# A change to a kernel

A Trainium2 kernel in raw Bass. Each change is traced through the code before it is run; then its result is given, and at the end why.

## The inputs

From the reference program:

~~~python
D_MODEL = 1024
BATCH = 1
SEQ = 512
DEPTH = 2
DEC_BATCH = 8
DEC_SEQ = 4
PAST_LEN = 2048
PAGE_SIZE = 128
F32 = jnp.float32
BRANCH_WIDTH = D_MODEL // 2
N_BRANCH = 4
A_HEAD_DIM = 64
A_HEADS = BRANCH_WIDTH // A_HEAD_DIM
A_KV_HEADS = A_HEADS // 2
IDX_HEADS = 8
IDX_DIM = 64
TOPK_MAX = 256
Q_BLOCK = 128
R_HEADS = 4
R_DK = BRANCH_WIDTH // R_HEADS
R_DV = BRANCH_WIDTH // R_HEADS
R_CHUNK = 128
ROPE_BASE = 10000.0
H_HEADS = 4
H_DK = 128
H_DV = BRANCH_WIDTH // H_HEADS
H_CHUNK = 64
MIN_FORGET = 1e-30
M_HEAD_DIM = 64
M_HEADS = BRANCH_WIDTH // M_HEAD_DIM
M_INNER = M_HEADS * M_HEAD_DIM
M_GROUPS = 2
M_STATE = 128
M_CONV = 4
M_CHUNK = 128
M_CONV_DIM = M_INNER + 2 * M_GROUPS * M_STATE
D_FF = -(-8 * D_MODEL // (3 * 256)) * 256
RMS_EPS = 1e-6
GN_EPS = 1e-6
MASK_VALUE = -1e30
SPLIT_POINTS = tuple(sum(SPLIT_SIZES[:i + 1]) for i in range(len(SPLIT_SIZES) - 1))
D_IN = sum(SPLIT_SIZES)
kernel_name = 'hybrid_dsa_retnet_hgrn2_mamba2_step'
~~~

The reference program's inputs, by name, type and shape:

~~~text
x_prompt: float32 [1, 512, 1024]
x_sample: float32 [8, 4, 1024]
cache_k: float32 [2, 160, 128, 4, 64]
cache_v: float32 [2, 160, 128, 4, 64]
cache_kidx: float32 [2, 160, 128, 64]
state_ret: float32 [2, 8, 4, 128, 128]
state_hgrn: float32 [2, 8, 4, 128, 128]
state_ssm: float32 [2, 8, 8, 64, 128]
state_conv: float32 [2, 8, 3, 1024]
page_table: int32 [8, 16]
norm1_g: float32 [2, 1024]
w_in: float32 [2, 1024, 11344]
q_norm_g: float32 [2, 64]
k_norm_g: float32 [2, 64]
lb_param: float32 [2, 512]
hgrn_norm_g: float32 [2, 128]
A_log: float32 [2, 8]
dt_bias: float32 [2, 8]
D_skip: float32 [2, 8]
conv_w: float32 [2, 4, 1024]
conv_b: float32 [2, 1024]
ssm_norm_g: float32 [2, 512]
w_branch: float32 [2, 4, 512, 1024]
w_out: float32 [2, 1024, 1024]
norm2_g: float32 [2, 1024]
w_gu: float32 [2, 1024, 5632]
w_down: float32 [2, 2816, 1024]
~~~

## The kernel

This version passes the check below. Parts that the changes do not touch are left out, as marked.

~~~python
from contextlib import ExitStack
import numpy as np
import concourse.bass as bass
from concourse import mybir
ALU = mybir.AluOpType
ACT = mybir.ActivationFunctionType
F32 = mybir.dt.float32
I32 = mybir.dt.int32
AX = mybir.AxisListType.X
P = 128
DM = 1024
SEQ = 512
DEPTH = 2
NB = 8
# ... lines 15 to 17 left out
T = SEQ + NS
# ... lines 19 to 22 left out
KC = DM // P
DFF = 2816
FC = DFF // P
# ... lines 26 to 30 left out
A_Q, A_K, A_V, A_IQ, A_IK, A_IW = 0, 512, 768, 1024, 1536, 1600
# ... lines 32 to 42 left out
AN = 17840
def constants():
# ... lines 45 to 61 left out
    sums, masks = [], [np.eye(P)]
    for lv in range(7):
        w = 1 << lv
        block = i // (2 * w)
        right = (i // w) % 2 == 1
# ... lines 67 to 93 left out
    put("eps", np.full((P, 1), EPS))
    rep = np.zeros((NS, 2, 4, 8, TS))
    for b in range(NB):
        for tq in range(TS):
            rep[b * TS + tq, b // 4, b % 4, :, tq] = 1
    put("rep", rep)
    r = np.arange(P)
    wsel = np.zeros((P, 2, NB, TS))
    for g in range(2):
        wsel[r, g, 4 * g + r // 32, r % TS] = 1
    put("wsel", wsel)
    put("sum4", r[:, None] % NS == t[None])
    put("block", r[:, None] % 32)
    put("hsel", (r[:, None] // TS) % 8 == np.arange(8)[None])
# ... lines 108 to 114 stand in the diff
    with es:
        sems, stage_sems, stage_stack = {}, {}, [None]
        def S(name):
            if name in LAYER_SEMS:
                if name not in sems:
                    sems[name] = es.enter_context(nc.semaphore(name))
                return sems[name]
            if name not in stage_sems:
                stage_sems[name] = stage_stack[0].enter_context(nc.semaphore(name))
            return stage_sems[name]
        def part(run, *args):
            with ExitStack() as stack:
                stage_stack[0] = stack
                run(*args)
                with nc.Block() as block:
                    @block.sync
                    def _(sp):
                        for sem in stage_sems.values():
                            sp.sem_clear(sem)
# ... lines 134 to 141 left out
        xT_ = sb("xT", KC * T)
        hT_ = sb("hT", KC * T)
        brT_ = sb("branchT", 16 * T)
# ... lines 145 to 149 left out
        stage = sb("stage", 4 * 512)
        arena = sb("arena", AN)
        spill = nc.dram_tensor("spill", [9, T, 512], F32).ap()
        spill_x = nc.dram_tensor("spill_x", [DM, T], F32).ap()
        spill_q = nc.dram_tensor("spill_q", [512, T], F32).ap()
        spill_dt = nc.dram_tensor("spill_dt", [T, 8], F32).ap()
        saved_x = nc.dram_tensor("saved_x", [DM, T], F32).ap().rearrange("(c p) t -> p c t", p=P)
        ps = [es.enter_context(nc.psum_tensor(f"ps{i}", [P, 512], F32)) for i in range(8)]
        xT = xT_[:, :].rearrange("p (c t) -> p c t", c=KC)
        hT = hT_[:, :].rearrange("p (c t) -> p c t", c=KC)
        brT = brT_[:, :].rearrange("p (c t) -> p c t", c=16)
        slot = [ring_[:, i * 4096:(i + 1) * 4096] for i in range(2)]
        def K(name):
            return cst[:, C[name][0]:C[name][0] + C[name][1]]
        ident, ones, tri, after = K("ident"), K("ones"), K("tri"), K("after")
        eps = K("eps")
        sg = arena[:, AN - 4 * T:AN].rearrange("p (c t) -> p c t", c=4)
# ... lines 167 to 170 left out
        class Arena:
            def __init__(self, t, at=0, end=None):
                self.t, self.at, self.end = t, at, end
            def take(self, *dims):
                n = int(np.prod(dims))
                a = self.t[:, self.at:self.at + n]
                self.at += n
                assert self.end is None or self.at <= self.end, self.at
                if len(dims) == 1:
                    return a
                names = "abcd"[:len(dims)]
                return a.rearrange(f"p ({' '.join(names)}) -> p {' '.join(names)}",
                                   **{x: d for x, d in zip(names, dims)})
# ... lines 184 to 190 left out
        class Chain:
            def __init__(self, name):
                self.sem, self.n = S(name), 0
            def link(self, eng, ins):
                ins.then_inc(self.sem, 1)
                self.n += 1
                eng.wait_ge(self.sem, self.n)
        vch, ach = Chain("dve_step"), Chain("act_step")
        jobs = [("aq", A_Q, 512), ("akv", A_K, 512), ("iq", A_IQ, 512), ("ikiw", A_IK, 72)]
        jobs += [(f"r{i}", R_Q + 512 * i, 512) for i in range(3)] + [("c2", C_Q + 1024, 512), ("r3", R_Q + 1536, 512)]
        jobs += [("c0", C_Q, 512), ("c3", C_Q + 1536, 512), ("z", M_Z, 512), ("c1", C_Q + 512, 512)]
        jobs += [("xbc0", M_X, 512), ("xbc1", M_X + 512, 512), ("dt", M_DT, 8)]
        for n in range(4):
            for db in range(2):
                if n == 0 and db == 0:
                    jobs += [("gate00", GATES, 512)]
                n2, d2 = n + db, 1 - db
                if n2 < 4:
                    jobs += [(f"gate{n2}{d2}", GATES + n2 * DM + d2 * 512, 512)]
# ... lines 210 to 226 stand in the diff
                lay = bass.ds(l, 1)
                if name[:2] == "wb":
                    src = inp["w_branch"][lay, at[0]].rearrange("o (c p) n -> p (o c) n", p=P)[:, :, at[1] * 512:at[1] * 512 + 512]
                    sp.dma_start(dst[:, 0:4, :], src).then_inc(S(f"weights_in{j % 2}"), 16)
                elif name[:2] == "wo":
                    src = inp["w_out"][lay].rearrange("o (c p) n -> p (o c) n", p=P)[:, :, at * 512:at * 512 + 512]
                    sp.dma_start(dst, src).then_inc(S(f"weights_in{j % 2}"), 16)
                elif name[:2] == "gu":
                    src = inp["w_gu"][lay].rearrange("o (c p) (u n) -> p u (o c) n", p=P, u=2)
                    for u in range(2):
# ... lines 237 to 244 stand in the diff
                    sp.dma_start(dst[:, :, 0:w], src).then_inc(S(f"weights_in{j % 2}"), 16)
            issued[0] = max(issued[0], upto)
        def arrived(pe, j):
            n = sum(32 if jobs[i][0][:2] == "gu" else 16 for i in range(j % 2, j + 1, 2))
            pe.wait_ge(S(f"weights_in{j % 2}"), n)
        tiles = [(tt * P, P) for tt in range(NT)] + [(SEQ, NS)]
        kpe, kact = [0], [0]
# ... lines 252 to 263 stand in the diff
                table += [(name, True, tt, 0, KC, "act") for tt in range(5)]
            END[name] = len(table)
        starts = [0]
        for row in table:
            starts.append(starts[-1] + row[4])
        def spilled_by(name, w):
            n = sum(2 if row[0] == "c1" else 1 for row in table[:END[name]] if row[0] not in ("aq", "akv", "iq", "ikiw"))
            return 16 * len(range(w, n, 4))
        def in_strips(k):
            name, natural, at, _, _, _ = table[k]
            return natural and at == NT and jobs[J[name]][2] == 512
        def taken_by(k):
            return "taken_" + table[k][5], sum(1 for row in table[:k + 1] if row[5] == table[k][5])
        def product(pe, k, c):
            name, natural, at, half, kn, _ = table[k]
            j = J[name]
            if c == 0:
                if k == 0 or table[k - 1][0] != name:
                    arrived(pe, j)
                    if name == "wo0":
                        pe.wait_ge(S("merged"), 48)
                if k >= 2:
                    sem, n = taken_by(k - 2)
# ... lines 287 to 294 stand in the diff
                w = jobs[j][2]
                if in_strips(k):
                    for x in range(4):
                        mm = pe.matmul(bank[x * NS:x * NS + NS, 0:P], hT[:, c, t0:t0 + m], slot3(j)[:, c, x * P:x * P + P],
                                       start=(c == 0), stop=(c == kn - 1))
                else:
                    mm = pe.matmul(bank[0:m, 0:w], hT[:, c, t0:t0 + m], slot3(j)[:, c, 0:w], start=(c == 0), stop=(c == kn - 1))
            else:
                if name[:2] == "wb":
                    src = brT[:, 4 * jobs[j][1][0] + c, half * HALF:half * HALF + HALF]
                elif name[:2] == "wo":
                    src = mg[:, c, half * HALF:half * HALF + HALF]
                else:
                    src = hT[:, c, half * HALF:half * HALF + HALF]
                mm = pe.matmul(bank[:, 0:HALF], slot3(j)[:, c, at:at + P], src, start=(c == 0), stop=(c == kn - 1))
            if c == kn - 1:
                mm.then_inc(S("proj_ready"), 1)
        keep_at, spills = {}, [0]
        def take_act(act, k):
# ... lines 314 to 316 left out
            act.wait_ge(S("proj_ready"), k + 1)
            bank = ps[6 + k % 2]
# ... lines 319 to 324 left out
            elif name == "akv" and in_strips(k):
                for x in range(4):
                    dst = keep_at["kn" if x < 2 else "vn"][0:m, at, x % 2 * P:x % 2 * P + P]
# ... lines 328 to 330 left out
            elif name == "akv":
                act.activation(keep_at["kn"][0:m, at, :], bank[0:m, 0:256], ACT.Copy)
                ins = act.activation(keep_at["vn"][0:m, at, :], bank[0:m, 256:512], ACT.Copy)
            elif name == "iq":
                ins = act.activation(keep_at["iqT"][:, at // P, t], bank[:, 0:HALF], ACT.Copy)
            elif name == "ikiw":
                for u in range(2):
                    act.activation(keep_at["ikd"][0:m, at, u, :], bank[0:m, 0:64], ACT.Copy)
                ins = act.activation(keep_at["iwn"][0:m, at, :], bank[0:m, 64:72], ACT.Copy, scale=8 ** -0.5)
            elif name[:4] == "gate":
                dst = gates[int(name[5])]
                if name == "gate01" and at == 0 and half == 0:
                    act.wait_ge(S("x_saved"), 16)
                ins = act.activation(dst[:, at // P, t], bank[:, 0:HALF], ACT.Copy)
                if at == 3 * P and half == 1:
                    ach.link(act, ins)
                    ins = act.activation(dst, dst, ACT.Sigmoid)
# ... lines 348 to 355 stand in the diff
                    act.wait_ge(S(f"spilled{i}"), 16 * n)
                st = stage[:, i * 512:i * 512 + 512]
                if name[:3] == "xbc":
                    c = 4 * int(name[3]) + at // P
                    ins = act.activation(st[:, 0:HALF], bank[:, 0:HALF], ACT.Copy)
                    dst, src = (spill_x[c * P:c * P + P, t], st[:, 0:HALF])
                elif name == "c0":
                    ins = act.activation(st[:, 0:HALF], bank[:, 0:HALF], ACT.Silu)
                    dst, src = (spill_q[at:at + P, t], st[:, 0:HALF])
                elif name == "dt":
                    ins = act.activation(st[0:m, 0:8], bank[0:m, 0:8], ACT.Copy)
                    dst, src = (spill_dt[t0:t0 + m, :], st[0:m, 0:8])
                else:
                    row = 8 if name == "z" else int(name[1]) + (4 if name[0] == "c" else 0)
                    fn = ACT.Silu if name in ("r3", "c3", "z") else ACT.Sigmoid if name == "c1" else ACT.Copy
                    if in_strips(k):
                        ins = act.activation(st[:, 0:P], bank[:, 0:P], fn)
                        dst, src = (spill[row, t0:t0 + m, :].rearrange("t (x n) -> x t n", x=4), st[:, 0:P])
                    else:
                        ins = act.activation(st[0:m, :], bank[0:m, :], fn)
                        dst, src = (spill[row, t0:t0 + m, :], st[0:m, :])
# ... lines 377 to 389 left out
                ins.then_inc(S("taken_act"), 1)
                act.wait_ge(S("taken_act"), taken_by(k)[1])
                act.dma_start(dst, src).then_inc(S(f"spilled{i}"), 16)
# ... lines 393 to 395 left out
            ins.then_inc(S("taken_act"), 1)
        merges = [0]
        def take_dve(dve, k):
# ... lines 399 to 401 left out
            dve.wait_ge(S("proj_ready"), k + 1)
            bank = ps[6 + k % 2]
            t = slice(half * HALF, half * HALF + HALF)
            if name[:2] == "wb":
                n, db = jobs[J[name]][1]
                dve.wait_ge(S("taken_act"), taken_by(END[f"gate{n}{db}"] - 1)[1])
                gate = gates[db][:, at // P, t]
                dst = mg[:, db * 4 + at // P, t]
                if n == 0:
                    dve.tensor_tensor(dst, bank[:, 0:HALF], gate, ALU.mult).then_inc(S("taken_dve"), 1)
                else:
                    tm = merge_tmp[:, k % 2, :]
                    dve.tensor_tensor(tm, bank[:, 0:HALF], gate, ALU.mult).then_inc(S("taken_dve"), 1)
                    dve.wait_ge(S("taken_dve"), taken_by(k)[1])
                    dve.tensor_tensor(dst, dst, tm, ALU.add).then_inc(S("merged"), 1)
                    merges[0] += 1
                    dve.wait_ge(S("merged"), merges[0])
            elif name[:2] == "wo":
                dst = xT[:, jobs[J[name]][1] * 4 + at // P, t]
                if name == "wo0" and at == 0 and half == 0:
                    dve.wait_ge(S("x_left_back"), 16)
# ... lines 423 to 435 stand in the diff
                    k = max(i for i in range(len(table)) if starts[i] <= x)
                    product(eng, k, x - starts[k])
                done["pe"] = max(done["pe"], upto)
                return
            k = max(i for i in range(len(table)) if starts[i] < max(upto, 1))
# ... lines 441 to 450 stand in the diff
            done[who] = max(done[who], upto)
        def finish_to(who, eng, name):
            if who == "pe":
                fill_to("pe", eng, starts[END[name]])
            else:
                take_to(who, eng, END[name])
        class Share:
            def __init__(self, last, weights):
                self.a = {w: starts_at[0] for w in ("pe", "act", "dve")}
                self.a0, self.b = starts_at[0], starts[END[last]]
                self.cum = np.cumsum(weights) / np.sum(weights)
                self.p = {"pe": 0, "act": 0, "dve": 0}
                self.last = last
                starts_at[0] = self.b
            def point(self, who, eng):
# ... lines 466 to 472 left out
        def prologue():
            ar = Arena(arena, 0, AN)
            xnat = ar.take(5, DM)
            with nc.Block() as block:
                @block.sync
                def _(sp):
                    sp.dma_start(cst[:, :], inp["consts"]).then_inc(S("consts_in"), 16)
                    sp.dma_start(xnat[:, 0:4, :], inp["x_prompt"].rearrange("o (t p) d -> p (o t) d", p=P)).then_inc(S("x_in"), 16)
                    sp.dma_start(xnat[0:NS, 4, :], inp["x_sample"].rearrange("b t d -> (b t) d")).then_inc(S("x_in"), 16)
                    with nc.allow_non_contiguous_dma(reason="page numbers, four pages to a chunk"):
                        for pg in range(4):
                            src = inp["page_table"].rearrange("(o b) (c g) -> g o (b c)", o=1, g=4)[pg]
                            sp.dma_start(rows_at[pg * 32:pg * 32 + 32, :], src.broadcast_to([32, NB * 4])).then_inc(S("pages_in"), 16)
                    sp.dma_start(lbt[:, :], inp["lb_param"].rearrange("(o l) n -> o (l n)", o=1).broadcast_to([P, 2 * 512])).then_inc(S("lb_in"), 16)
                    sp.wait_ge(S("x_in"), 32)
                @block.tensor
                def _(pe):
                    pe.wait_ge(S("consts_in"), 16)
                    pe.wait_ge(S("x_in"), 32)
                    for c in range(KC):
                        if c >= 2:
                            pe.wait_ge(S("x_taken"), c - 1)
                        for tt, (t0, m) in enumerate(tiles):
                            dst = ps[c % 2][:, t0:t0 + m] if m == P else ps[2 + c % 2][:, 0:m]
# ... lines 497 to 499 left out
                def _(act):
                    for c in range(KC):
                        act.wait_ge(S("x_turned"), c + 1)
                        act.activation(xT[:, c, 0:SEQ], ps[c % 2][:, :], ACT.Copy)
                        act.activation(xT[:, c, SEQ:T], ps[2 + c % 2][:, 0:NS], ACT.Copy).then_inc(S("x_taken"), 1)
# ... lines 505 to 507 left out
                def _(dve):
# ... lines 509 to 516 left out
                    dve.tensor_tensor(l1, l1, tmp, ALU.subtract).then_inc(S("lb_shifted"), 1)
# ... lines 518 to 526 left out
        with nc.Block() as block:
            @block.sync
            def _(sp):
                sp.sem_clear(S("dve_step"))
        vch.n = 0
        rstd = brT_[:, 0:T]
        def rms_dve(dve, gain, with_params, l):
            for c in range(KC):
                dve.tensor_tensor(hT[:, c, :], xT[:, c, :], xT[:, c, :], ALU.mult).then_inc(S("sq_ready"), 1)
# ... lines 536 to 540 left out
            for c in range(KC):
                dve.scalar_tensor_tensor(hT[:, c, :], xT[:, c, :], gain[:, c:c + 1], rstd, ALU.mult, ALU.mult).then_inc(S("h_ready"), 1)
# ... lines 543 to 554 left out
        def load_params(sp, l):
            lay = bass.ds(l, 1)
            def col(name):
# ... lines 558 to 561 left out
            with nc.allow_non_contiguous_dma(reason="small columns of parameters"):
                sp.dma_start(g1, col("norm1_g")).then_inc(S("params_in"), 16)
                sp.dma_start(g2, col("norm2_g")).then_inc(S("params_in"), 16)
                sp.dma_start(cb, col("conv_b")).then_inc(S("params_in"), 16)
                for j in range(4):
                    sp.dma_start(cw[:, j, :], inp["conv_w"][lay, j].rearrange("o (c p) -> p (o c)", p=P)).then_inc(S("params_in"), 16)
            for dst, name in ((gq, "q_norm_g"), (gk, "k_norm_g"), (ghg, "hgrn_norm_g"), (dtb, "dt_bias"),
                              (alog, "A_log"), (dskip, "D_skip"), (gssm, "ssm_norm_g")):
                sp.dma_start(dst, row(name)).then_inc(S("params_in"), 16)
        def stage_a(l):
            lay = bass.ds(l, 1)
# ... lines 573 to 582 left out
            kn = ar.take(5, 256)
# ... lines 584 to 588 left out
            with nc.Block() as block:
                @block.sync
                def _(sp):
                    stream(sp, 1, l)
                    load_params(sp, l)
                    sp.dma_start(saved_x, xT).then_inc(S("x_saved"), 16)
# ... lines 595 to 617 left out
            with nc.Block() as block:
                @block.vector
                def _(dve):
                    for a, nh, ss, g, sem in ((qn, 8, ssq, gq, "q"), (kn, 4, ssk, gk, "k")):
                        a2 = a.rearrange("p t (h d) -> p (t h) d", d=64)
                        t2 = tmp.rearrange("p t n -> p (t n)")[:, 0:5 * nh * 64].rearrange("p (g d) -> p g d", d=64)
                        vch.link(dve, dve.tensor_tensor(t2, a2, a2, ALU.mult))
                        dve.tensor_reduce(ss, t2, AX, ALU.add).then_inc(S("qk_sq"), 1)
                        dve.wait_ge(S("qk_rstd"), 1 if sem == "q" else 2)
                        vch.link(dve, dve.tensor_tensor(a2, a2, bc(ss, 2, 64), ALU.mult))
                        dve.tensor_tensor(a2, a2, bc(g, 1, 5 * nh), ALU.mult).then_inc(S(sem + "_normed"), 1)
# ... lines 629 to 633 left out
                def _(act):
# ... lines 635 to 639 left out
                    for g in range(10):
                        act.wait_ge(S("a_turned"), g + 1)
                        if g < 9:
                            dst = qT[:, g] if g < 4 else k2T[:, g - 4] if g < 8 else ikT
# ... lines 644 to 651 left out
                def _(pe):
# ... lines 653 to 655 left out
                    for g in range(10):
# ... lines 657 to 666 left out
                        for i, (t0, m) in enumerate(tiles):
                            if g < 4:
                                src = qn[0:m, i, g * P:g * P + P]
                            elif g < 8:
                                src = kdup[0:m, i, g - 4].rearrange("p u d -> p (u d)")
                            else:
                                src = ikd[0:m, i].rearrange("p u d -> p (u d)")
                            dst = ps[g % 2][:, t0:t0 + m] if m == P else ps[2 + g % 2][:, 0:m]
# ... lines 675 to 679 left out
                def _(sp):
# ... lines 681 to 683 left out
                    sp.dma_start(rows("k_prompt"), kn[:, 0:4, :]).then_inc(S("a_stored"), 16)
                    sp.dma_start(rows("v_prompt"), vn[:, 0:4, :]).then_inc(S("a_stored"), 16)
                    sp.dma_start(out["kidx_prompt"][lay].rearrange("o b (t p) d -> p (o b t) d", p=P), ikd[:, 0:4, 0, :]).then_inc(S("a_stored"), 16)
                    sp.dma_start(out["k_sample"][lay].rearrange("o b t h d -> (o b t) (h d)"), kn[0:NS, 4, :]).then_inc(S("a_stored"), 16)
                    sp.dma_start(out["v_sample"][lay].rearrange("o b t h d -> (o b t) (h d)"), vn[0:NS, 4, :]).then_inc(S("a_stored"), 16)
                    sp.dma_start(out["kidx_sample"][lay].rearrange("o b t d -> (o b t) d"), ikd[0:NS, 4, 0, :]).then_inc(S("a_stored"), 16)
# ... lines 690 to 698 left out
            weights = []
# ... lines 700 to 831 left out
        def topk(dve, score, work, bias, m8, k):
# ... lines 833 to 835 left out
            for r in range(k // 8):
                src = score if r == 0 else work
# ... lines 838 to 841 left out
        def stage_a_sample(l, idx_at, keep, vn, kTs, iwn, qT, ikT, iqT):
# ... lines 843 to 866 left out
            def gather(pool, dst, name, b, c, sem):
                src = inp[name].rearrange("l n (k x) g d -> (l n k) (x g d)" if name != "cache_kidx" else "l n (k x) d -> (l n k) (x d)", x=4)
                at = bass.IndirectOffsetOnAxis(ap=rows_at[:, b * 4 + c:b * 4 + c + 1], axis=0)
                pool.indirect_dma_start(dst, None, src, at, bounds_check=n_rows - 1).then_inc(S(sem), 16)
# ... lines 871 to 876 left out
            with nc.Block() as block:
# ... lines 878 to 909 left out
                def _(pe):
# ... lines 911 to 913 left out
                    def turn_kidx(s):
# ... lines 915 to 918 left out
                        for x in range(2):
                            for y in range(2):
                                src = kx[:, s % 4, x, 2 * y:2 * y + 2].rearrange("p z d -> p (z d)")
# ... lines 922 to 1082 left out
                def _(dve):
# ... lines 1084 to 1113 left out
                    for g in range(2):
                        for c in range(5):
# ... lines 1116 to 1118 left out
                            dst, add = St[:, g, c * 512:c * 512 + w], ps[4 + u % 2][:, 0:w]
                            if c < 4:
                                dst, add = dst.rearrange("r (x p) -> r x p", x=4), add.rearrange("r (p x) -> r x p", x=4)
                            dve.tensor_tensor(dst, dst, add, ALU.add).then_inc(S("bias_added"), 1)
# ... lines 1123 to 1130 left out
                    for h in range(8):
                        r, j, g2 = (h % 2) * 64, h // 4, (h // 2) % 2
                        src = ps[0][g2 * 64:g2 * 64 + 64, :].rearrange("p (j b h t) -> p j b h t", j=2, b=NB, h=8)[:, j, :, h, :]
                        dve.tensor_copy(brT[r:r + 64, h // 2, SEQ:T].rearrange("p (b t) -> p b t", b=NB), src)
        GAMMA = [1.0 - 2.0 ** (-5 - h) for h in range(4)]
        def stage_retention(l):
            lay = bass.ds(l, 1)
# ... lines 1138 to 1142 left out
            t1, t2 = ar.take(512), ar.take(512)
# ... lines 1144 to 1152 left out
            with nc.Block() as block:
# ... lines 1154 to 1312 left out
                def _(sp):
# ... lines 1314 to 1330 left out
                    sp.dma_start(xT[:, 0:4, :], spill_q.rearrange("(c p) t -> p c t", p=P)).then_inc(S("q_in"), 16)
                    sp.wait_ge(S("b_prompt_state"), 1)
                    sp.dma_start(out["ret_prompt"][lay].rearrange("o b h d e -> d (o b h) e"), Sp).then_inc(S("ret_stored"), 16)
                    stream(sp, job0 + 4, l)
                    sp.wait_ge(S("b_state_new"), 8)
                    sp.dma_start(out["ret_sample"][lay].rearrange("o b h d e -> d (o b h) e"), S0.rearrange("p b h e -> p (b h) e")).then_inc(S("ret_stored"), 16)
        def stage_hgrn(l):
            lay = bass.ds(l, 1)
# ... lines 1339 to 1372 left out
            with nc.Block() as block:
# ... lines 1374 to 1391 left out
                def _(pe):
# ... lines 1393 to 1411 left out
                    def products(i, hp):
# ... lines 1413 to 1417 left out
                        for hh in range(2):
                            h = 2 * hp + hh
                            x = E[hp][:, hh]
                            for s in range(6):
                                bank = ps[1] if s < 4 else ps[2]
                                at = s % 4 * P + h * NS
                                for mb in range(4):
                                    c = slice(mb * 32, mb * 32 + 32)
                                    left = kT[:, h, c] if s < 2 else x[:, s, c]
                                    right = qT[:, h, t0 + mb * 32:t0 + mb * 32 + 32] if s == 0 else x[:, s, c]
# ... lines 1428 to 1432 left out
                    def outputs(i):
                        pe.wait_ge(S("c_A"), i + 1)
                        if i:
                            pe.wait_ge(S("c_y"), i)
                        for h in range(4):
                            o = ps[3][:, h * P:h * P + P]
                            mm = pe.matmul(o, A[:, h, :], v(i)[:, h * P:h * P + P], start=True, stop=(i == 0))
                            if i:
                                mm = pe.matmul(o, QD[:, h, :], Sp[:, h, :], start=False, stop=True)
                        mm.then_inc(S("c_out"), 1)
                        pe.wait_ge(S("c_kd"), i + 1)
                        for h in range(4):
                            mm = pe.matmul(ps[1][:, h * P:h * P + P], kd[i % 2][:, h * P:h * P + P], v(i)[:, h * P:h * P + P])
                        mm.then_inc(S("c_state"), 1)
# ... lines 1447 to 1489 left out
                    for s in range(3):
                        for h in range(4):
                            left = Ez[:, h, 2] if s == 2 else kTs[:, h]
                            right = Ez[:, h, s] if s else qT[:, h, SEQ:T]
# ... lines 1494 to 1744 left out
                def _(sp):
                    last = J["wb11"]
                    for i in range(1, 4):
# ... lines 1748 to 1750 left out
                        if i == 1:
                            sp.wait_ge(S("ret_stored"), 32)
                            for b in range(0, NB, 2):
                                sp.dma_start(S0[:, b:b + 2].rearrange("p b h e -> p (b h) e"),
                                             inp["state_hgrn"][lay, b:b + 2].rearrange("o b h d e -> d (o b h) e")).then_inc(S("c_state_in"), 16)
# ... lines 1756 to 1765 left out
                    sp.dma_start(out["hgrn_prompt"][lay].rearrange("o b h d e -> d (o b h) e"), Sp).then_inc(S("hgrn_stored"), 16)
                    stream(sp, last + 3, l)
        def stage_ssm(l):
            lay = bass.ds(l, 1)
# ... lines 1770 to 1785 left out
            with nc.Block() as block:
# ... lines 1787 to 1819 left out
                def _(act):
# ... lines 1821 to 1830 left out
                    for c in range(8):
# ... lines 1832 to 1835 left out
                        act.activation(xc[:, c, SEQ:T], accs[:, c % 2, :], ACT.Silu).then_inc(S("conv_taken"), 1)
# ... lines 1837 to 1861 left out
                def _(sp):
                    for w in range(4):
                        sp.wait_ge(S(f"spilled{w}"), spilled_by("dt", w))
                    sp.dma_start(xT[:, 0:4, :], saved_x[:, 0:4, :]).then_inc(S("x_left_back"), 16)
                    sp.dma_start(cst_in[0:24, :], inp["state_conv"][lay].rearrange("o b j n -> (o b j) n")).then_inc(S("conv_in"), 16)
# ... lines 1867 to 1874 left out
                    sp.dma_start(out["hgrn_sample"][lay].rearrange("o b h d e -> d (o b h) e"), S0).then_inc(S("hgrn_stored"), 16)
                    stream(sp, J["wb21"] + 1, l)
                    sp.wait_ge(S("conv_state_ready"), 1)
                    sp.dma_start(out["conv_prompt"][lay].rearrange("o b j n -> (o b j) n"), cp[0:3, :]).then_inc(S("conv_stored"), 16)
                    sp.dma_start(out["conv_sample"][lay].rearrange("o b j n -> (o b j) n"), cs[0:24, :]).then_inc(S("conv_stored"), 16)
# ... lines 1880 to 1894 left out
            def load_state(sp):
                for b in range(0, NB, 2):
                    sp.dma_start(h0[:, b:b + 2].rearrange("p b q s -> p (b q) s"),
                                 inp["state_ssm"][lay, b:b + 2].rearrange("o b (q x) p s -> (x p) (o b q) s", x=2)).then_inc(S("ssm_in"), 16)
            share = Share("wb21", [1, 4] + [2, 2, 2, 2, 1] * 5)
            job0 = J["wb21"] - 1
            with nc.Block() as block:
                @block.sync
                def _(sp):
# ... lines 1904 to 1913 left out
                    sp.dma_start(out["ssm_sample"][lay].rearrange("o b (q x) p s -> (x p) (o b q) s", x=2), h0.rearrange("p b q s -> p (b q) s")).then_inc(S("ssm_stored"), 16)
                    sp.wait_ge(S("ssm_prompt_ready"), 1)
                    sp.dma_start(out["ssm_prompt"][lay].rearrange("o b (q x) p s -> (x p) (o b q) s", x=2), hp.rearrange("p (q s) -> p q s", q=4)).then_inc(S("ssm_stored"), 16)
# ... lines 1917 to 2119 left out
        def stage_merge(l):
            with nc.Block() as block:
                @block.sync
                def _(sp):
                    stream(sp, J["wo0"] + 1, l)
                    sp.wait_ge(S("taken_dve"), taken_by(END["wb31"] - 1)[1])
                    sp.dma_start(xT[:, 4:8, :], saved_x[:, 4:8, :]).then_inc(S("x_back"), 16)
                    stream(sp, J["wo1"] + 3, l)
                    sp.wait_ge(S("ssm_stored"), 32)
                @block.tensor
                def _(pe):
                    finish_to("pe", pe, "wo1")
                @block.scalar
                def _(act):
                    finish_to("act", act, "wo1")
                @block.vector
# ... lines 2136 to 2144 stand in the diff
                    stream(sp, len(jobs), l)
# ... lines 2146 to 2183 stand in the diff
            part(stage_hgrn, l)
            part(stage_ssm, l)
            part(stage_merge, l)
            part(stage_ff, l)
            with nc.Block() as block:
                @block.sync
                def _(sp):
                    for name in LAYER_SEMS:
                        sp.sem_clear(S(name))
        def epilogue():
            ar = Arena(arena, 0, AN)
            yn = ar.take(5, DM)
            with nc.Block() as block:
# ... lines 2197 to 2227 left out
def build(nc, arrays):
    inp = {n: nc.dram_tensor(f"in_{n}", a.shape, mybir.dt.from_np(a.dtype), kind="ExternalInput").ap() for n, a in arrays.items()}
# ... lines 2230 to 2240 left out
~~~

## The check

Each version is built for the chip and then run in the instruction-level simulator with its race detector on. The run must end, and the outputs must be finite and agree with the reference within bounds. A version can fail by a data race, a semaphore race, a deadlock, NaN or inf, wrong values, a read of memory that it has not written, or a refusal by the build. The simulator fills memory that was never written with NaN and refuses most reads of bytes that still belong to an earlier tile. The race detector takes semaphore waits and drains, with what follows from them, as order. Queue order serves between TensorE's matmuls and transposes, except in the row-tile case below; on another engine it does not order a compute instruction's write after an earlier compute instruction's read, whatever the distance. It also counts as data races, when nothing orders them, two engines on one PSUM bank and 32-partition quadrant, reads included; two matmuls from different row tiles of one tiling mode into one bank and quadrant; and two Pool instructions in which different Q7 cores both read or both write the same 16 partitions, the cores being counted from each operand's start partition. A wait on an engine's compute instruction covers its earlier compute instructions. Most reads of SBUF or PSUM bytes last written under another tensor's name are refused, padding included.

## Change 1, to the kernel above

~~~diff
--- before.py
+++ after.py
@@ -108,7 +108,7 @@
     return c.astype(np.float32)
 HALF = T // 2
 LN_EXP = "natural_log_exp_and_others"
-LAYER_SEMS = ("proj_ready", "taken_act", "taken_dve", "weights_in0", "weights_in1", "down_job_done", "dve_step", "act_step",
+LAYER_SEMS = ("proj_ready", "taken_act", "taken_dve", "weights_in0", "weights_in1", "dve_step", "act_step",
               "merged", "spilled0", "spilled1", "spilled2", "spilled3", "h_ready", "next_tile_in", "ret_stored", "hgrn_stored", "ssm_stored", "x_saved", "x_back", "x_left_back", "q_in")
 def trunk(nc, inp, out):
     es = ExitStack()
@@ -210,17 +210,20 @@
                 jobs += [(f"wb{n}{db}", (n, db), 512)]
         jobs += [(f"wo{db}", db, 512) for db in range(2)]
         jobs += [(f"gu{i}", i, 512) for i in range(11)]
-        jobs += [(f"dn{db}{r}", (db, r), 512) for db in range(2) for r in range(3)]
+        jobs += [(f"dn{m}", m, 256) for m in range(8)]
         J = {name: i for i, (name, _, _) in enumerate(jobs)}
         issued = [0]
+        ff_order = [None]
         def slot3(j):
             return slot[j % 2].rearrange("p (c n) -> p c n", c=KC)
         def stream(sp, upto, l):
             for j in range(issued[0], min(upto, len(jobs))):
                 name, at, w = jobs[j]
                 if j >= 2:
-                    if jobs[j - 2][0][:2] == "dn":
-                        sp.wait_ge(S("down_job_done"), j - 2 - J["dn00"] + 1)
+                    before = jobs[j - 2][0]
+                    if before[:2] in ("gu", "dn"):
+                        pair = 22 + int(before[2:]) if before[:2] == "dn" else 2 * int(before[2:]) + 1
+                        sp.wait_ge(S("product_done"), ff_order[0][pair, 4])
                     else:
                         sp.wait_ge(S("proj_ready"), END[jobs[j - 2][0]])
                 dst = slot3(j)
@@ -237,8 +240,9 @@
                         sp.dma_start(dst[:, :, u * 256:u * 256 + 256],
                                      src[:, u, :, at * 256:at * 256 + 256]).then_inc(S(f"weights_in{j % 2}"), 16)
                 elif name[:2] == "dn":
-                    n = min(8, FC - 8 * at[1])
-                    src = inp["w_down"][lay].rearrange("o (c p) n -> p (o c) n", p=P)[:, at[1] * 8:at[1] * 8 + n, at[0] * 512:at[0] * 512 + 512]
+                    c, n = (0, 12) if at < 4 else (12, 10)
+                    src = inp["w_down"][lay].rearrange("o (c p) n -> p (o c) n", p=P)[:, c:c + n, at % 4 * 256:at % 4 * 256 + 256]
+                    dst = slot[j % 2].rearrange("p (c n) -> p c n", n=256)
                     sp.dma_start(dst[:, 0:n, :], src).then_inc(S(f"weights_in{j % 2}"), 16)
                 else:
                     src = inp["w_in"][lay].rearrange("o (c p) n -> p (o c) n", p=P)[:, :, at:at + w]
@@ -252,12 +256,9 @@
         table = []
         END = {}
         for name, _, _ in jobs:
-            if name[:2] == "dn":
+            if name[:2] in ("gu", "dn"):
                 continue
-            if name[:2] == "gu":
-                for col in (0, 256, 128, 384):
-                    table += [(name, False, col, half, KC, "dve" if col >= 256 else "act") for half in range(2)]
-            elif name[:2] in ("ga", "wb", "wo", "iq", "xb", "c0"):
+            if name[:2] in ("ga", "wb", "wo", "iq", "xb", "c0"):
                 by = "dve" if name[:2] in ("wb", "wo") else "act"
                 table += [(name, False, dc * P, half, 4 if name[:2] == "wb" else KC, by) for dc in range(4) for half in range(2)]
             else:
@@ -287,8 +288,6 @@
                     pe.wait_ge(S(sem), n)
             if k == 0:
                 pe.wait_ge(S("h_ready"), c + 1)
-            if name == "gu0" and table[k - 1][0] != name:
-                pe.wait_ge(S("h_ready"), KC + c + 1)
             bank = ps[6 + k % 2]
             if natural:
                 t0, m = tiles[at]
@@ -348,8 +347,6 @@
                     ins.then_inc(S("taken_act"), 1)
                     act.preload_act_table_set(LN_EXP)
                     return
-            elif name[:2] == "gu":
-                ins = act.activation(sg[:, at // P, t], bank[:, 0:HALF], ACT.Silu)
             else:
                 i, n = spills[0] % 4, spills[0] // 4
                 if n:
@@ -423,13 +420,7 @@
                 if name == "wo1" and at == 0 and half == 0:
                     dve.wait_ge(S("x_back"), 16)
                 dve.tensor_tensor(dst, dst, bank[:, 0:HALF], ALU.add).then_inc(S("taken_dve"), 1)
-            else:
-                gate = k - 2
-                dve.wait_ge(S("taken_act"), taken_by(gate)[1])
-                n = 2 * jobs[J[name]][1] + (at - 256) // P
-                dve.tensor_tensor(ff_ref[0][:, n, t], bank[:, 0:HALF], sg[:, (at - 256) // P, t], ALU.mult).then_inc(S("taken_dve"), 1)
         done = {"pe": 0, "act": 0, "dve": 0}
-        ff_ref = [None]
         def fill_to(who, eng, upto):
             if who == "pe":
                 for x in range(done["pe"], upto):
@@ -441,10 +432,9 @@
             take_to(who, eng, k - 1)
         def take_to(who, eng, upto):
             for k in range(done[who], upto):
-                if who == "act" and (table[k][0][:4] == "gate" or table[k][0][:2] == "gu") and table[k][5] == "act":
+                if who == "act" and table[k][0][:4] == "gate" and table[k][5] == "act":
                     last = [i for i in range(k) if table[i][5] == "dve" and
-                            (table[k][0][:4] == "gate" and table[i][0][3:] == table[k][0][5:] or
-                             table[k][0][:2] == "gu" and (table[i][0][:2] == "wo" or table[i][2] - 256 == table[k][2]))]
+                            table[i][0][3:] == table[k][0][5:]]
                     if last:
                         eng.wait_ge(S("taken_dve"), taken_by(last[-1])[1])
                 (take_act if who == "act" else take_dve)(eng, k)
@@ -2136,9 +2126,58 @@
                 def _(dve):
                     finish_to("dve", dve, "wo1")
         def stage_ff(l):
-            ar = Arena(arena, 0, AN - 4 * T)
-            ff = ar.take(FC, T)
-            ff_ref[0] = ff
+            ff = Arena(arena, 0, AN - 4 * T).take(FC, T)
+            ff_end = FC * T
+            rest = Arena(arena, ff_end, AN - 4 * T)
+            br = Arena(brT_, T, 16 * T)
+            t_gu = br.take(3, 4, HALF)
+            t_dn = [br.take(3, 6, HALF), Arena(hT_, 0, KC * T).take(3, 5, HALF)]
+            s_gu = [Arena(arena, ff_end, AN - 4 * T).take(3, 4, P), Arena(stage, 0, 4 * 512).take(3, 4, P)]
+            s_dn = [rest.take(3, 6, P), Arena(brT_, T, 16 * T).take(3, 6, P)]
+            part_of = [[sg[:, u + 2 * b, h * HALF:h * HALF + HALF] for u in range(2) for h in range(2)] for b in range(2)]
+            lo, hi = slice(0, HALF), slice(HALF, T)
+            n_gu, n_dn = 22, 8
+            seven = (1, 6, 2, 7, 5, 3, 4)
+            event = {1: 0, 6: 1, 2: 2, 7: 3, 5: 4, 3: 5, 4: 6}
+            order, free, bank_of, freed_by = {}, [(0, 0)] * 8, {}, {}
+            def place(n, p):
+                order[n, p] = len(order) + 1
+                b = min(range(8), key=lambda i: free[i])
+                bank_of[n, p], freed_by[n, p] = b, free[b]
+                free[b] = (6 * n + event[p], n + 1 if p == 1 else 0)
+            for first, count in ((0, n_gu), (n_gu, 4), (n_gu + 4, 4)):
+                u = 0
+                if first <= n_gu:
+                    for n, p in [(0, 1), (0, 2), (1, 1), (1, 2)] + [(n, p) for n in range(2) for p in (6, 7, 5, 3, 4)]:
+                        place(first + n, p)
+                    u = 2
+                for n in range(first + u, first + count):
+                    for p in seven:
+                        place(n, p)
+            ff_order[0] = order
+            def bank(n, p):
+                return ps[bank_of[n, p]][:, lo]
+            def kn(n):
+                return 4 if n < n_gu else 6 if n < n_gu + 4 else 5
+            def weights(n):
+                k = kn(n)
+                if n < n_gu:
+                    w, a, b = slot3(J[f"gu{n // 2}"]), n % 2 * P, 256 + n % 2 * P
+                else:
+                    w = slot[J[f"dn{n - n_gu}"] % 2].rearrange("p (c n) -> p c n", n=256)
+                    a, b = 0, P
+                return w[:, 0:k, a:a + P], w[:, k:2 * k, a:a + P], w[:, 0:k, b:b + P], w[:, k:2 * k, b:b + P]
+            def sums(n):
+                if n < n_gu:
+                    return s_gu[n % 2]
+                return s_dn[n % 2][:, :, 0:kn(n), :]
+            def right(n):
+                k = kn(n)
+                src, c, t = (hT, 0, t_gu) if n < n_gu else (ff, 0, t_dn[0]) if n < n_gu + 4 else (ff, 12, t_dn[1])
+                return (src[:, c:c + k, lo], src[:, c:c + k, hi], src[:, c + k:c + 2 * k, lo], src[:, c + k:c + 2 * k, hi],
+                        t[:, 0], t[:, 1], t[:, 2])
+            def job_of(n):
+                return J[f"gu{n // 2}"] if n < n_gu else J[f"dn{n - n_gu}"]
             with nc.Block() as block:
                 @block.sync
                 def _(sp):
@@ -2146,38 +2185,133 @@
                 @block.tensor
                 def _(pe):
                     rms_pe(pe)
-                    finish_to("pe", pe, "gu10")
-                    sem, n = taken_by(len(table) - 1)
-                    pe.wait_ge(S(sem), n)
-                    for db in range(2):
-                        for r in range(3):
-                            j = J[f"dn{db}{r}"]
-                            arrived(pe, j)
-                            for c in range(min(8, FC - 8 * r)):
-                                fc = 8 * r + c
-                                for dc in range(4):
-                                    w = slot3(j)[:, c, dc * P:dc * P + P]
-                                    if db and fc == 0:
-                                        pe.wait_ge(S("down_taken"), dc + 1)
-                                    for half in range(2):
-                                        mm = pe.matmul(ps[2 * dc + half][:, 0:HALF], w, ff[:, fc, half * HALF:half * HALF + HALF],
-                                                       start=(fc == 0), stop=(fc == FC - 1))
-                            mm.then_inc(S("down_job_done"), 1)
+                    for n, p in order:
+                        k = kn(n)
+                        l11, l12, l21, l22 = weights(n)
+                        s = sums(n)
+                        r11, r12, r21, r22, t1, t2, t4 = right(n)
+                        left, r = {1: (l11, r11), 2: (l12, r21), 3: (s[:, 2], r22), 4: (l22, t4), 5: (s[:, 0], t1),
+                                   6: (s[:, 1], t2), 7: (l21, r12)}[p]
+                        if p == 1:
+                            arrived(pe, job_of(n))
+                            if n == 0:
+                                pe.wait_ge(S("h_ready"), 2 * KC)
+                            if n in (n_gu, n_gu + 4):
+                                pe.wait_ge(S("pair_done"), 12 if n == n_gu else n_gu)
+                        if p == 6:
+                            pe.wait_ge(S("s_ready"), n + 1)
+                            if n in (0, n_gu, n_gu + 4):
+                                pe.wait_ge(S("t_ready"), 1 + (n > 0) + (n > n_gu))
+                        taken, copied = freed_by[n, p]
+                        if copied:
+                            pe.wait_ge(S("p1_copied"), copied)
+                        elif taken:
+                            pe.wait_ge(S("product_taken"), taken)
+                        for c in range(k):
+                            mm = pe.matmul(bank(n, p), left[:, c, :], r[:, c, :], start=(c == 0), stop=(c == k - 1))
+                        mm.then_inc(S("product_done"), 1)
                 @block.scalar
                 def _(act):
                     rms_act(act)
-                    finish_to("act", act, "gu10")
+                    def copy_p1(n):
+                        if n >= n_gu + 2:
+                            act.wait_ge(S("product_taken"), 6 * (n - 2) + 2)
+                        elif n >= 2:
+                            act.wait_ge(S("pair_done"), n - 1)
+                        act.wait_ge(S("product_done"), order[n, 1])
+                        act.activation(part_of[n % 2][0], bank(n, 1), ACT.Copy).then_inc(S("p1_copied"), 1)
+                    for n in range(n_gu + n_dn):
+                        if n in (0, n_gu):
+                            copy_p1(n)
+                            copy_p1(n + 1)
+                        elif n not in (1, n_gu + 1):
+                            copy_p1(n)
+                        if n < n_gu:
+                            c11, c12, _, _ = part_of[n % 2]
+                            act.wait_ge(S("product_taken"), 6 * n + 2)
+                            act.activation(c11, c11, ACT.Silu).then_inc(S("gate_lo"), 1)
+                            act.wait_ge(S("product_taken"), 6 * n + 5)
+                            act.activation(c12, c12, ACT.Silu).then_inc(S("gate_hi"), 1)
                 @block.vector
                 def _(dve):
+                    def left_sums(n):
+                        arrived(dve, job_of(n))
+                        if n >= 2:
+                            dve.wait_ge(S("product_done"), order[n - 2, 3])
+                        if n == n_gu + 1:
+                            dve.wait_ge(S("product_done"), order[n_gu - 1, 4])
+                        l11, l12, l21, l22 = weights(n)
+                        s = sums(n)
+                        vch.link(dve, dve.tensor_tensor(s[:, 0], l21, l22, ALU.add))
+                        vch.link(dve, dve.tensor_tensor(s[:, 1], s[:, 0], l11, ALU.subtract))
+                        dve.tensor_tensor(s[:, 2], l12, s[:, 1], ALU.subtract)
+                        dve.tensor_tensor(l21, l11, l21, ALU.subtract).then_inc(S("s_ready"), 1)
+                    def right_sums(n, step):
+                        r11, r12, r21, r22, t1, t2, t4 = right(n)
+                        if step == 0:
+                            vch.link(dve, dve.tensor_tensor(t1, r12, r11, ALU.subtract))
+                        elif step == 1:
+                            vch.link(dve, dve.tensor_tensor(t2, r22, t1, ALU.subtract))
+                        elif step == 2:
+                            dve.tensor_tensor(t4, r21, t2, ALU.subtract)
+                        else:
+                            dve.tensor_tensor(r12, r22, r12, ALU.subtract).then_inc(S("t_ready"), 1)
+                    def outputs(n):
+                        a, u2, u3, c22 = part_of[n % 2]
+                        p2, p3, p4, p5, p6, p7 = (bank(n, p) for p in range(2, 8))
+                        gu, f = n < n_gu, (n - n_gu) % 4
+                        x11, x12, x21, x22 = xT[:, 2 * f, lo], xT[:, 2 * f, hi], xT[:, 2 * f + 1, lo], xT[:, 2 * f + 1, hi]
+                        dve.wait_ge(S("p1_copied"), n + 1)
+                        dve.wait_ge(S("product_done"), order[n, 6])
+                        dve.tensor_tensor(u2, a, p6, ALU.add).then_inc(S("product_taken"), 1)
+                        dve.wait_ge(S("product_done"), order[n, 2])
+                        if gu:
+                            dve.tensor_tensor(a, a, p2, ALU.add).then_inc(S("product_taken"), 1)
+                        else:
+                            vch.link(dve, dve.tensor_tensor(x11, x11, a, ALU.add))
+                            dve.tensor_tensor(x11, x11, p2, ALU.add).then_inc(S("product_taken"), 1)
+                        dve.wait_ge(S("product_done"), order[n, 7])
+                        dve.wait_ge(S("product_taken"), 6 * n + 1)
+                        dve.tensor_tensor(u3, u2, p7, ALU.add).then_inc(S("product_taken"), 1)
+                        if not gu:
+                            vch.link(dve, dve.tensor_tensor(x12, x12, u2, ALU.add))
+                            dve.wait_ge(S("product_taken"), 6 * n + 3)
+                            vch.link(dve, dve.tensor_tensor(x22, x22, u3, ALU.add))
+                            vch.link(dve, dve.tensor_tensor(x21, x21, u3, ALU.add))
+                        dve.wait_ge(S("product_done"), order[n, 5])
+                        dve.wait_ge(S("product_taken"), 6 * n + 3)
+                        if gu:
+                            dve.tensor_tensor(c22, u3, p5, ALU.add)
+                        else:
+                            dve.tensor_tensor(x22, x22, p5, ALU.add)
+                        c12 = u2 if gu else x12
+                        c21 = u3 if gu else x21
+                        dve.tensor_tensor(c12, c12, p5, ALU.add).then_inc(S("product_taken"), 1)
+                        dve.wait_ge(S("product_done"), order[n, 3])
+                        dve.wait_ge(S("product_taken"), 6 * n + 4)
+                        dve.tensor_tensor(c12, c12, p3, ALU.add).then_inc(S("product_taken"), 1)
+                        dve.wait_ge(S("product_done"), order[n, 4])
+                        dve.tensor_tensor(c21, c21, p4, ALU.add).then_inc(S("product_taken"), 1)
+                        if gu:
+                            dve.wait_ge(S("product_taken"), 6 * n + 6)
+                            dve.wait_ge(S("gate_lo"), n + 1)
+                            dve.tensor_tensor(ff[:, n, lo], c21, a, ALU.mult)
+                            dve.wait_ge(S("gate_hi"), n + 1)
+                            dve.tensor_tensor(ff[:, n, hi], c22, c12, ALU.mult).then_inc(S("pair_done"), 1)
+                    left_sums(0)
                     rms_dve(dve, g2, False, l)
-                    finish_to("dve", dve, "gu10")
-                    for db in range(2):
-                        dve.wait_ge(S("down_job_done"), 3 * (db + 1))
-                        for dc in range(4):
-                            for half in range(2):
-                                x = xT[:, db * 4 + dc, half * HALF:half * HALF + HALF]
-                                ins = dve.tensor_tensor(x, x, ps[2 * dc + half][:, 0:HALF], ALU.add)
-                            ins.then_inc(S("down_taken"), 1)
+                    dve.wait_ge(S("h_ready"), 2 * KC)
+                    for step in range(4):
+                        right_sums(0, step)
+                    left_sums(1)
+                    for n in range(n_gu + n_dn):
+                        outputs(n)
+                        if 14 <= n < 18:
+                            right_sums(n_gu, n - 14)
+                        if n_gu <= n < n_gu + 4:
+                            right_sums(n_gu + 4, n - n_gu)
+                        if n + 2 < n_gu + n_dn:
+                            left_sums(n + 2)
         with nc.Fori(0, DEPTH) as l:
             part(stage_a, l)
             part(stage_retention, l)
~~~

### Trace

1. Hunks in order.
 - `LAYER_SEMS` loses `down_job_done`.
 - Jobs `dn` go from 6 of 512 columns to 8 of 256. `stream` waits on `product_done` with `ff_order[0][pair, 4]` for slots last used by `gu`/`dn`.
 - The `dn` load becomes 12 or 10 rows of 256 in a slot.
 - `table` drops `gu`; the `gu` branches of `product`, `take_act`, `take_dve` and `take_to` go, with `ff_ref`.
 - `stage_ff` is rewritten as a seven-product Winograd scheme. It has 22 gate/up pairs and 8 down blocks; banks 0-7 come from `place`; sums live in `arena`, `stage`, `brT_`, `hT_`; parts live in `sg`. New stage semaphores are `product_done`, `product_taken`, `p1_copied`, `pair_done`, `s_ready`, `t_ready`, `gate_lo`, `gate_hi`.

2. Space, with T = 544 and HALF = 272. `ff` takes 22*544 = 11968 of AN - 4T = 15664. `s_dn[0]` takes 2304 more and ends at 14272. In `brT_`, `t_gu` is 544..3808 and `t_dn[0]` is 3808..8704, exactly 16T. `t_dn[1]` is 4080 of 4352 in `hT_`; `s_gu[1]` is 1536 of 2048 in `stage`. A slot holds 16 rows of 256 and 12 are used. All fit.

3. Is the algebra right? S1 = l21+l22, S2 = S1-l11, S4 = l12-S2, S3 = l11-l21 in place. T1 = r12-r11, T2 = r22-T1, `t4` = r21-T2, T3 = r22-r12 in place. `t4` has the sign opposite to the usual form, and `c21 = u3 + p4` adds it, which agrees. C11 = P1+P2; C12 = P1+P6+P5+P3; C22 = u3+P5. For `gu` the rows are gate and up, so `ff` = up * silu(gate). For `dn` the sums go into xT chunks 2f and 2f+1. The values are right if ordered.

4. Slot reuse: gu2 waits `order[1, 4]`, dn0 waits pair 19, dn1 pair 21, dn2 pair 22. P6 of a pair waits `s_ready`, so product 4 follows the Vector reads and the in-place `l21` write. Earlier calls of `stream` reach only gu1 (`J["wo1"] + 3`), whose predecessor is wo1, so the `None` in `ff_order` is never indexed. Closed.

5. Bank schedule by hand. (0,1) b0, (0,2) b1, (1,1) b2, (1,2) b3, (0,6) b4, (0,7) b5, (0,5) b6, (0,3) b7. (0,4) takes b0 after `p1_copied` 1; (1,6) takes b4 after `product_taken` 1. Then n=2: P1 b0 at 6, P6 b2 at `p1_copied` 2, P2 b4 at 7. In the steady state the free list after pair n is (6n,0), (6n,n+1), 6n+1..6n+6. After n=21 it is 126, (126,22), 127..132. Then (22,1), (22,2), (23,1), (23,2) take the first four, and (22,4) waits `p1_copied` 23. The event counts match the Vector order p6, p2, p7, p5, p3, p4. A bank is always refilled behind its reader; no bank conflict appears.

6. Deadlock? `left_sums(n)` follows outputs(n-2) and waits product 3 of n-2, which needs nothing later. ACT copies P1 of 0 and 1 first, as the order of PE needs. (22,6) needs `t_ready` 2, given after outputs(17). (26,6) needs 3, given after outputs(25), which needs no product of 26. No cycle.

7. Overlaid buffers: `s_dn[1]` lies over `t_gu`, but `left_sums(23)` waits `order[21, 4]`. `s_dn[0]` over `s_gu[0]` waits `order[20, 3]`, behind products 5 and 6. `t_dn[1]` in `hT_` is written after outputs(22), past all gate/up products. `right_sums(22, 0)` reads `ff` chunks 0-5 after outputs(14) has waited `product_taken` 90, behind those writes. `stage` is free, since `spilled_by("dt", w)` was waited in the earlier stage. Closed.

8. Same-engine order on Vector in `outputs`, gate/up branch, n = 0. `a, u2, u3, c22 = part_of[0]`. First `dve.tensor_tensor(u2, a, p6, ALU.add).then_inc(S("product_taken"), 1)` reads `a`. Then `dve.wait_ge(S("product_done"), order[n, 2])` and `dve.tensor_tensor(a, a, p2, ALU.add)` writes `a`. Is the write ordered behind the earlier read? A wait on `product_taken` 1 would do it, but that wait, `6 * n + 1`, stands only later, before u3. The wait in between is for `order[0, 2]` = 2, a product issued before (0,6) = 5, so it implies nothing about the Vector add. `p1_copied` likewise precedes both.

9. Does a later pair get the order indirectly? In the steady state P2 of pair n waits only for a bank freed at 6(n-1)+1 (for n=2: 7), an event of the pair before. So PE never waits for 6n+1 ahead of P2 of n. The pattern is unordered in all 22 gate/up pairs. Vector queue order is not order under the check's terms for a write after an earlier read. The Trainium skill's VectorE page states that its drain is a start-to-start gap rather than a fence, for read-after-write; it gives no order for this case either.

10. The neighbouring accesses, for contrast. `u3 = u2 + p7` follows a wait on 6n+1. The in-place `c12` (u2) write follows 6n+3, covering the u3 read. The in-place `c21` (u3) write follows 6n+4, which covers the c22 read. In the down blocks `a` is not overwritten by Vector, and the xT updates that add `a`, u2 or u3 go through `vch.link`. The copy of P1 into `a` waits `pair_done` n-1 or `product_taken` 6(n-2)+2. ACT's Silu on c11 waits 6n+2. Only the `a` rewrite lacks its wait.

11. Weighing: sums, banks, counts and space close. One fault stays open: the write of `part_of[n % 2][0]` by `a + p2` against the preceding read of it by `a + p6`, met at the first pair on every schedule. The expected result is a data race reported in SBUF (`arena`, the `sg` region); the values themselves would probably be correct.

Verdict before the run: it fails with a data race (chance of passing: 10 in 100).

### Result

The version passed the check. It also gave the right result on a Trainium2 chip.

## Why change 1 passed

A near version was refused by the build:

~~~text
AssertionError: tensor_tensor: in0 and in1 cannot both be in PSUM; an instruction reads at most one non-scalar input from PSUM (copy one to SBUF first)
  line 128, in part: run(*args)
  line 2219, in stage_ff: @block.vector
  line 2291, in _: outputs(n)
  line 2250, in outputs: dve.tensor_tensor(c11, p1, p2, ALU.add).then_inc(S("product_taken"), 1)
~~~

From that version to this one (the hunks that bear on the fault; one other is left out):

~~~diff
--- before.py
+++ after.py
@@ -2138,16 +2138,16 @@
             lo, hi = slice(0, HALF), slice(HALF, T)
             n_gu, n_dn = 22, 8
-            seven = (1, 2, 6, 7, 5, 3, 4)
-            event = {2: 1, 1: 2, 6: 2, 7: 3, 5: 4, 3: 5, 4: 6}
-            order, free, bank_of, freed_by = {}, [0] * 8, {}, {}
+            seven = (1, 6, 2, 7, 5, 3, 4)
+            event = {1: 0, 6: 1, 2: 2, 7: 3, 5: 4, 3: 5, 4: 6}
+            order, free, bank_of, freed_by = {}, [(0, 0)] * 8, {}, {}
             def place(n, p):
                 order[n, p] = len(order) + 1
                 b = min(range(8), key=lambda i: free[i])
                 bank_of[n, p], freed_by[n, p] = b, free[b]
-                free[b] = 6 * n + event[p]
+                free[b] = (6 * n + event[p], n + 1 if p == 1 else 0)
             for first, count in ((0, n_gu), (n_gu, 4), (n_gu + 4, 4)):
                 u = 0
                 if first <= n_gu:
-                    for n, p in [(0, 1), (0, 2), (1, 1), (1, 2)] + [(0, p) for p in seven[2:]] + [(1, p) for p in seven[2:]]:
+                    for n, p in [(0, 1), (0, 2), (1, 1), (1, 2)] + [(n, p) for n in range(2) for p in (6, 7, 5, 3, 4)]:
                         place(first + n, p)
                     u = 2
@@ -2203,6 +2203,9 @@
                             if n in (0, n_gu, n_gu + 4):
                                 pe.wait_ge(S("t_ready"), 1 + (n > 0) + (n > n_gu))
-                        if freed_by[n, p]:
-                            pe.wait_ge(S("product_taken"), freed_by[n, p])
+                        taken, copied = freed_by[n, p]
+                        if copied:
+                            pe.wait_ge(S("p1_copied"), copied)
+                        elif taken:
+                            pe.wait_ge(S("product_taken"), taken)
                         for c in range(k):
                             mm = pe.matmul(bank(n, p), left[:, c, :], r[:, c, :], start=(c == 0), stop=(c == k - 1))
@@ -2211,10 +2214,23 @@
                 def _(act):
                     rms_act(act)
-                    for n in range(n_gu):
-                        c11, c12, _, _ = part_of[n % 2]
-                        act.wait_ge(S("product_taken"), 6 * n + 1)
-                        act.activation(c11, c11, ACT.Silu).then_inc(S("gate_lo"), 1)
-                        act.wait_ge(S("product_taken"), 6 * n + 5)
-                        act.activation(c12, c12, ACT.Silu).then_inc(S("gate_hi"), 1)
+                    def copy_p1(n):
+                        if n >= n_gu + 2:
+                            act.wait_ge(S("product_taken"), 6 * (n - 2) + 2)
+                        elif n >= 2:
+                            act.wait_ge(S("pair_done"), n - 1)
+                        act.wait_ge(S("product_done"), order[n, 1])
+                        act.activation(part_of[n % 2][0], bank(n, 1), ACT.Copy).then_inc(S("p1_copied"), 1)
+                    for n in range(n_gu + n_dn):
+                        if n in (0, n_gu):
+                            copy_p1(n)
+                            copy_p1(n + 1)
+                        elif n not in (1, n_gu + 1):
+                            copy_p1(n)
+                        if n < n_gu:
+                            c11, c12, _, _ = part_of[n % 2]
+                            act.wait_ge(S("product_taken"), 6 * n + 2)
+                            act.activation(c11, c11, ACT.Silu).then_inc(S("gate_lo"), 1)
+                            act.wait_ge(S("product_taken"), 6 * n + 5)
+                            act.activation(c12, c12, ACT.Silu).then_inc(S("gate_hi"), 1)
                 @block.vector
                 def _(dve):
@@ -2242,18 +2258,19 @@
                             dve.tensor_tensor(r12, r22, r12, ALU.subtract).then_inc(S("t_ready"), 1)
                     def outputs(n):
-                        c11, u2, u3, c22 = part_of[n % 2]
-                        p1, p2, p3, p4, p5, p6, p7 = (bank(n, p) for p in range(1, 8))
+                        a, u2, u3, c22 = part_of[n % 2]
+                        p2, p3, p4, p5, p6, p7 = (bank(n, p) for p in range(2, 8))
                         gu, f = n < n_gu, (n - n_gu) % 4
                         x11, x12, x21, x22 = xT[:, 2 * f, lo], xT[:, 2 * f, hi], xT[:, 2 * f + 1, lo], xT[:, 2 * f + 1, hi]
+                        dve.wait_ge(S("p1_copied"), n + 1)
+                        dve.wait_ge(S("product_done"), order[n, 6])
+                        dve.tensor_tensor(u2, a, p6, ALU.add).then_inc(S("product_taken"), 1)
                         dve.wait_ge(S("product_done"), order[n, 2])
                         if gu:
-                            dve.tensor_tensor(c11, p1, p2, ALU.add).then_inc(S("product_taken"), 1)
+                            dve.tensor_tensor(a, a, p2, ALU.add).then_inc(S("product_taken"), 1)
                         else:
-                            vch.link(dve, dve.tensor_tensor(x11, x11, p1, ALU.add))
+                            vch.link(dve, dve.tensor_tensor(x11, x11, a, ALU.add))
                             dve.tensor_tensor(x11, x11, p2, ALU.add).then_inc(S("product_taken"), 1)
-                        dve.wait_ge(S("product_done"), order[n, 6])
-                        dve.tensor_tensor(u2, p1, p6, ALU.add).then_inc(S("product_taken"), 1)
                         dve.wait_ge(S("product_done"), order[n, 7])
-                        dve.wait_ge(S("product_taken"), 6 * n + 2)
+                        dve.wait_ge(S("product_taken"), 6 * n + 1)
                         dve.tensor_tensor(u3, u2, p7, ALU.add).then_inc(S("product_taken"), 1)
                         if not gu:
~~~

The change could most easily have broken on the operands of the Vector sums. P1 must be added to P6 and to P2, and all three products lie in PSUM. The near version wrote `dve.tensor_tensor(c11, p1, p2, ALU.add)`, and the build refused it: in0 and in1 cannot both be in PSUM. The Trainium skill's PSUM page gives the same limit and says that the chip reads the second such input as zeros.

Here ACT first runs `act.activation(part_of[n % 2][0], bank(n, 1), ACT.Copy).then_inc(S("p1_copied"), 1)`. Vector waits `dve.wait_ge(S("p1_copied"), n + 1)` and adds `a, p6` and `a, p2` (in the down blocks `x11, a` and `x11, p2` in place of the second), so no add reads more than one PSUM bank.

The bank of P1 is now released by the copy. PE waits `p1_copied` for it, for example count 1 before (0,4) and count 2 before (2,6). The copy overwrites `a` only after `pair_done` n-1, or after `product_taken` 6(n-2)+2 in the down blocks from pair 24.

No semaphore wait orders the rewrite of `a` after its read by the u2 add. The simulator reported nothing there. Its reason is not printed; likely it accepts this in-place update by one engine.

The trace in hindsight. The forecast was wrong. The false step is 11, with the verdict drawn from it: it expected a data race to be reported. Steps 8 and 9 are right that no wait that orders them stands between the read of `a` and `dve.tensor_tensor(a, a, p2, ALU.add)`. The stated check does say that queue order gives no such order; all the same nothing was reported for this pair, and no run shows why.

For the chip, step 9 is right that the VectorE page gives no order here. Its warning concerns a read after a write. The page also says that the next operation does not start until the pipe empties, but that one that is not held starts earlier; all operands here start at partition 0, so by its model the rewrite is not held. Both adds walk the same elements of `a` in the same order in a FIFO queue, so the rewrite likely follows the read.

No step asked whether any Vector add reads two PSUM operands, the rule that decided the near version; `u2, a, p6` and `a, a, p2` show it kept. The other counts, such as `product_taken` 90 and the banks of step 5, hold on a recount.

To carry over. When sums are taken straight from matmul banks, check that each Vector instruction has at most one tensor input in PSUM, and that the bank copied out is refilled only behind the copy, for example by a wait on the copy's own semaphore. An unlinked in-place rewrite on Vector, over exactly the elements that its predecessor read, was not reported here, so rate it as possible rather than certain.
